# A change to a kernel

A Trainium2 kernel in raw Bass. Each change is traced through the code before it is run; then its result is given, and at the end why.

## The inputs

From the reference program:

~~~python
D_MODEL = 1024
BATCH = 1
SEQ = 1024
DEPTH = 2
GRID_W = 64
CTX_LEN = 256
Q_BLOCK = 128
ROPE_BASE = 10000.0
RMS_EPS = 1e-6
LN_EPS = 1e-5
MLA_HEADS = 8
MLA_Q_LORA = 384
MLA_KV_LORA = 256
MLA_NOPE = 64
MLA_ROPE = 32
MLA_V = 64
MLA_QK = MLA_NOPE + MLA_ROPE
MLA_SCALE = MLA_QK ** -0.5
HEAD_DIM = 64
GQA_HEADS = 8
GQA_KV_HEADS = 2
GQA_GROUP = GQA_HEADS // GQA_KV_HEADS
GQA_SCALE = HEAD_DIM ** -0.5
MIX_WIDTH = MLA_HEADS * MLA_V + GQA_HEADS * HEAD_DIM
IN_SPLITS = (MLA_Q_LORA,
             MLA_Q_LORA + MLA_KV_LORA,
             MLA_Q_LORA + MLA_KV_LORA + MLA_ROPE,
             MLA_Q_LORA + MLA_KV_LORA + MLA_ROPE + GQA_HEADS * HEAD_DIM,
             MLA_Q_LORA + MLA_KV_LORA + MLA_ROPE + (GQA_HEADS + GQA_KV_HEADS) * HEAD_DIM)
IN_COLS = MLA_Q_LORA + MLA_KV_LORA + MLA_ROPE + (GQA_HEADS + 2 * GQA_KV_HEADS) * HEAD_DIM
N_GROUPS = 4
EXPERTS_PER_GROUP = 8
N_EXPERTS = N_GROUPS * EXPERTS_PER_GROUP
TOP_K = 2
D_FF_EXPERT = 512
MOE_BLOCK = 128
def setup_inputs(seed: int = 0) -> dict:
    key = jax.random.key(seed)
    ks = jax.random.split(key, 26)
    f32 = jnp.float32
    L, D = DEPTH, D_MODEL
    def nrm(k, shape, scale):
        return jax.random.normal(k, shape, f32) * scale
    return {
        "x": nrm(ks[0], (BATCH, SEQ, D), 1.0),
        "c": nrm(ks[1], (BATCH, D), 1.0),
        "ctx": nrm(ks[2], (BATCH, CTX_LEN, D), 1.0),
        "c_ctx": nrm(ks[3], (D,), 1.0),
        "w_ada": nrm(ks[4], (L, D, 6 * D), D ** -0.5),
        "b_ada": nrm(ks[5], (L, 6 * D), 0.02),
        "w_in": nrm(ks[6], (L, D, IN_COLS), D ** -0.5),
        "g_q_a": 1.0 + nrm(ks[7], (L, MLA_Q_LORA), 0.02),
        "w_q_b": nrm(ks[8], (L, MLA_Q_LORA, MLA_HEADS * MLA_QK), MLA_Q_LORA ** -0.5),
        "g_kv_a": 1.0 + nrm(ks[9], (L, MLA_KV_LORA), 0.02),
        "w_kv_b": nrm(ks[10], (L, MLA_KV_LORA, MLA_HEADS * (MLA_NOPE + MLA_V)), MLA_KV_LORA ** -0.5),
        "g_gqa_q": 1.0 + nrm(ks[11], (L, HEAD_DIM), 0.02),
        "g_gqa_k": 1.0 + nrm(ks[12], (L, HEAD_DIM), 0.02),
        "w_o": nrm(ks[13], (L, MIX_WIDTH, D), MIX_WIDTH ** -0.5 * BETA),
        "ln1_g": 1.0 + nrm(ks[14], (L, D), 0.02),
        "ln1_b": nrm(ks[15], (L, D), 0.02),
        "w_router_grp": nrm(ks[16], (L, D, N_GROUPS), D ** -0.5),
        "b_router_grp": nrm(ks[17], (L, N_GROUPS), 0.01),
        "w_router_exp": nrm(ks[18], (L, D, N_EXPERTS), D ** -0.5),
        "b_router_exp": nrm(ks[19], (L, N_EXPERTS), 0.01),
        "w_gate": nrm(ks[20], (L, N_EXPERTS, D, D_FF_EXPERT), D ** -0.5),
        "w_up": nrm(ks[21], (L, N_EXPERTS, D, D_FF_EXPERT), D ** -0.5),
        "w_down": nrm(ks[22], (L, N_EXPERTS, D_FF_EXPERT, D), D_FF_EXPERT ** -0.5 * BETA),
        "ln2_g": 1.0 + nrm(ks[23], (L, D), 0.02),
        "ln2_b": nrm(ks[24], (L, D), 0.02),
    }
def setup_inputs(seed=0):
    import zlib
    import numpy as np
    out = dict(_drawn_inputs(seed))
    spreads = {}
    factors = {'ctx': 4.284,
     'g_q_a': 8.0,
     'g_kv_a': 8.0,
     'g_gqa_q': 8.0,
     'g_gqa_k': 8.0,
     'b_router_grp': 8.0,
     'b_router_exp': 6.266}
    for name, (base, spread) in spreads.items():
        noise = np.random.default_rng([zlib.crc32(name.encode()), seed]).standard_normal(out[name].shape)
        drawn = base * np.exp(spread * noise) if base else spread * noise
        out[name] = __import__('jax').numpy.asarray(drawn.astype(out[name].dtype))
    for name, factor in factors.items():
        out[name] = (out[name] * factor).astype(out[name].dtype)
    return out
~~~

## The kernel

This version passes the check below. Parts that the changes do not touch are left out, as marked.

~~~python
import numpy as np
import concourse.bass as bass
from concourse import mybir
from contextlib import ExitStack, contextmanager
F32 = mybir.dt.float32
I32 = mybir.dt.int32
F32R = mybir.dt.float32r
ALU = mybir.AluOpType
ACT = mybir.ActivationFunctionType
AX = mybir.AxisListType
P = 128
D = 1024
SEQ = 1024
CTX = 256
DEPTH = 2
KC = D // P
CT = CTX // P
LT = SEQ // P
NT = CT + LT
# ... lines 20 to 34 left out
NGRP, PER, NE, TOPK, FF = 4, 8, 32, 2, 512
# ... lines 36 to 41 left out
NB = n_blocks(NT)
NJ = NB + NB % 2 + 2
FAR = 1 << 20
class Chain:
    def __init__(self, eng, sem):
        self.eng, self.sem, self.base, self.n = eng, sem, 0, 0
    def start(self, base):
        self.base, self.n = base, 0
    def step(self, ins):
        ins.then_inc(self.sem, 1)
        self.n += 1
        return self.base + self.n
    def link(self, ins):
        self.eng.wait_ge(self.sem, self.step(ins) + 1)
# ... lines 56 to 66 left out
def projections(nc, A, S, C, layer):
# ... lines 68 to 70 left out
    with ExitStack() as cx:
        new_semaphore = cx.enter_context(semaphores(nc))
        def sb(name, shape, dt=F32):
            return cx.enter_context(nc.sbuf_tensor(f"{name}{layer}", shape, dt))
        def sem(name, start=1):
            return new_semaphore(f"{name}{layer}", start)
# ... lines 77 to 84 left out
        hT = sb("hT", [P, KC, P])
# ... lines 86 to 111 left out
        if first_layer:
# ... lines 113 to 119 left out
            ad_small, ad_bias, ad_clear, row_clear, silu_done = sem("ad_small"), sem("ad_bias", 0), sem("ad_clear"), sem("row_clear"), sem("silu_done")
            mod_turned, mod_taken, ad_stored = sem("mod_turned"), sem("mod_taken"), sem("ad_stored")
        w_loaded, x_loaded = sem("w_loaded"), sem("x_loaded")
        prep = sem("prep", 0)
        t_full, freed, hi_done = sem("t_full"), [sem("freed0"), sem("freed1")], sem("hi_done")
# ... lines 125 to 130 left out
        block = cx.enter_context(nc.Block())
# ... lines 132 to 140 left out
        def _(sp):
# ... lines 142 to 170 left out
        def _(pool):
# ... lines 172 to 213 left out
        def _(act):
# ... lines 215 to 307 left out
        def _(dve):
# ... lines 309 to 377 left out
            def ad_take(step):
# ... lines 379 to 381 left out
                row = ad_row[:, bass.ds(step, 1), :].rearrange("p a n -> p (a n)")
# ... lines 383 to 423 left out
        def _(pe):
            ident = C["ident"]
# ... lines 426 to 528 left out
def attention(nc, S, C, layer):
# ... lines 530 to 535 left out
        for half in range(2):
# ... lines 537 to 541 left out
    def place(u):
# ... lines 543 to 563 left out
    turns = list(early)
# ... lines 565 to 579 left out
    with ExitStack() as cx:
        new_semaphore = cx.enter_context(semaphores(nc))
        def sb(n, shape, dt=F32):
            return cx.enter_context(nc.sbuf_tensor(f"at_{n}{layer}", shape, dt))
        def sem(n):
            return new_semaphore(f"at_{n}{layer}", 0)
# ... lines 586 to 601 left out
        k_loaded, g_loaded, v_loaded = [sem(f"k_loaded{s}") for s in range(2)], sem("g_loaded"), sem("v_loaded")
# ... lines 603 to 607 left out
        block = cx.enter_context(nc.Block())
# ... lines 609 to 615 left out
        def _(sp):
# ... lines 617 to 675 left out
        def _(pe):
# ... lines 677 to 701 left out
            def turn(v):
# ... lines 703 to 706 left out
                nc.tensor.transpose(sc[0:2 * na, 1280:1408], nm[:, v % 3, 0:2 * na], C["ident"][:, :]).then_inc(nm_full, 1)
# ... lines 708 to 728 left out
            def values(u, k):
                pair, t0, na, kb, nq = place(u)
                j = AT[u] + k
                if j == 0:
                    pe.wait_ge(v_loaded, 16)
# ... lines 734 to 774 left out
        def _(act):
# ... lines 776 to 784 left out
            def take_values(u):
# ... lines 786 to 789 left out
                nc.scalar.activation(raw[:, u % 2, 0:nq], op[:, 0:nq], ACT.Copy).then_inc(op_taken, 1)
            def take_sums(u):
                nq = U[u][2] * P
                act.wait_ge(r_full, u + 1)
                nc.scalar.activation(den[:, u % 2, 0:nq], op[:, 0:nq], ACT.Copy).then_inc(den_taken, 1)
            def take_row(v):
# ... lines 796 to 800 left out
                nc.scalar.activation(nmT[0:2 * na, n % 2, :], sc[0:2 * na, 1280:1408], ACT.Copy).then_inc(nm_out, 1)
            ones = C["ones"][:, 0:1]
            for s in range(2):
                nc.scalar.activation(km[QK:QK + 1, s, 0].rearrange("p h n -> p (h n)"),
                                     ones[QK:QK + 1, :].to_broadcast([1, 2 * NT * P]), ACT.Copy).then_inc(ones_set, 1)
            nc.scalar.activation(kl[HD:HD + 1, :, :].rearrange("p h n -> p (h n)"),
                                 ones[HD:HD + 1, :].to_broadcast([1, H_KV * NT * P]), ACT.Copy).then_inc(ones_set, 1)
# ... lines 808 to 821 left out
        def _(dve):
            def maximum(v, s):
                kb = U[v][3]
                dve.wait_ge(a_full, A_NO[v, s] + 1)
                nc.vector.tensor_reduce(nm[:, v % 3, s:s + 1], score_bank(A_NO[v, s])[:, 0:kb * P], AX.X, ALU.max, negate=True).then_inc(max_done, 1)
            def accumulate(u, k):
# ... lines 828 to 838 left out
                nc.vector.tensor_tensor(out, before, pt[:, j % PT, :, 0:nq], ALU.add).then_inc(acc_done, 1)
# ... lines 840 to 863 left out
        def _(pool):
            for u in range(len(U)):
                nq = U[u][2] * P
                pool.wait_ge(inv_done, pieces_done(u))
                if u >= 2:
                    pool.wait_ge(o_stored[u % 2], 16 * (u // 2))
                nc.gpsimd.tensor_tensor(ot[:, u % 2, 0:U[u][2], :].rearrange("p a n -> p (a n)"), raw[:, u % 2, 0:nq],
                                        rinv[:, u % 2, 0:nq], ALU.mult).then_inc(ot_ready, 1)
# ... lines 872 to 880 left out
def pool_rstd(nc, pool, C, mv, veps, rstd, mv_ready, eps_done, rstd_ready, t):
    pool.wait_ge(mv_ready, t + 2)
    nc.gpsimd.tensor_tensor(veps[:, :], mv[:, 1:2], C["eps"][:, 15:16], ALU.add).then_inc(eps_done, 1)
    pool.wait_ge(eps_done, t + 2)
    nc.gpsimd.tensor_tensor(rstd[:, :], veps[:, :], C["mhalf"][:, 0:1], ALU.pow).then_inc(rstd_ready, 1)
def mix_and_route(nc, A, S, C, LG, layer, stream):
    first, end = (0, CT) if stream == 0 else (CT, NT)
    n_tiles = end - first
    NR = NGRP + NE
    name = f"{'ctx' if stream == 0 else 'lat'}{layer}"
    with ExitStack() as cx:
        new_semaphore = cx.enter_context(semaphores(nc))
        def sb(n, shape):
            return cx.enter_context(nc.sbuf_tensor(f"mr_{n}_{name}", shape, F32))
        def sem(n, start=1):
            return new_semaphore(f"mr_{n}_{name}", start)
        w_o = sb("w_o", [P, KC, D])
        w_r = sb("w_r", [P, KC, NR])
        b_r = sb("b_r", [P, NR])
        bc = sb("bc", [P, 5, D])
        ot = sb("ot", [P, KC, P])
        xt = sb("xt", [P, D])
        oT = sb("oT", [P, KC, P])
# ... lines 904 to 909 stand in the diff
        veps = sb("veps", [P, 1])
        rstd = sb("rstd", [P, 1])
        filler = sb("filler", [P, 1])
        tp = [cx.enter_context(nc.psum_tensor(f"mr_tp{b}_{name}", [P, 4, P], F32)) for b in range(2)]
        mp = cx.enter_context(nc.psum_tensor(f"mr_mp_{name}", [P, D], F32))
        rp = cx.enter_context(nc.psum_tensor(f"mr_rp_{name}", [P, 512], F32))
        w_loaded, v_loaded, o_loaded, x_loaded = sem("w_loaded"), sem("v_loaded", 0), sem("o_loaded"), sem("x_loaded")
# ... lines 917 to 920 left out
        x1_ready, h_ready, out_stored = sem("x1_ready"), sem("h_ready"), sem("out_stored")
        block = cx.enter_context(nc.Block())
        STEPS = 9
        def row(ap, t):
            return ap.rearrange("(t p) n -> t p n", p=P)[bass.ds(t + first, 1)].rearrange("a p n -> p (a n)")
        @block.sync
        def _(sp):
            def load(t):
                sp.dma_start(ot[:, :, :], S["o_s"][bass.ds(t + first, 1)].rearrange("a p c n -> p (a c) n")).then_inc(o_loaded, 16)
            load(0)
            sp.dma_start(w_o[:, :, :], A["w_o"][layer].rearrange("(a p) n -> p a n", p=P)).then_inc(w_loaded, 16)
            with sp.Fori(1, n_tiles) as t:
                sp.wait_ge(o_taken, t + 1)
                load(t)
        @block.gpsimd
        def _(pool):
            for n, part in enumerate((2, 3, 4)):
                c0 = layer * 6 * D + part * D
# ... lines 939 to 946 stand in the diff
                pool_rstd(nc, pool, C, mv, veps, rstd, mv_ready, eps_done, rstd_ready, t)
        @block.scalar
        def _(act):
            def take_o(t):
                act.wait_ge(o_loaded, 16 * (t + 1) + 1)
                act.wait_ge(mix_full, 2 * t + 1)
                nc.scalar.activation(oT[:, :, :], ot[:, :, :], ACT.Copy).then_inc(o_taken, 1)
            def take_h(t):
                act.wait_ge(t_full, 2 * t + 2)
                nc.scalar.activation(hT[:, 0:4, :], tp[0][:, :, :], ACT.Copy).then_inc(t_act, 1)
            def load_x(t):
# ... lines 958 to 961 left out
                act.dma_start(xt[:, :], src).then_inc(x_loaded, 16)
            def store(t):
                act.wait_ge(x1_ready, t + 2)
                act.dma_start(row(S["x_s"], t), x1[:, :]).then_inc(out_stored, 16)
                act.wait_ge(h_ready, t + 2)
                act.dma_start(row(S["h_s"], t), h[:, :]).then_inc(out_stored, 16)
# ... lines 968 to 979 left out
        def _(pe):
# ... lines 981 to 984 left out
                        ins = nc.tensor.transpose(tp[b][:, k, :], src[:, bass.ts(4 * b + k, P)], C["ident"][:, :])
# ... lines 986 to 995 left out
            def route(t, taken):
                pe.wait_ge(h_ready, t + 2)
# ... lines 998 to 1004 left out
            pe.wait_ge(v_loaded, 144)
# ... lines 1006 to 1012 left out
        def _(dve):
            ch = Chain(dve, steps)
            def take_h(t):
                dve.wait_ge(t_full, 2 * t + 3)
                nc.vector.tensor_copy(hT[:, 4:8, :], tp[1][:, :, :]).then_inc(t_dve, 1)
            def norm(t):
# ... lines 1019 to 1024 left out
                dve.wait_ge(x_loaded, 16 * (t + 1) + 1)
                ch.link(nc.vector.scalar_tensor_tensor(u[:, :], xt[:, :], ALPHA, u[:, :], ALU.mult, ALU.add))
                def rs(ins):
                    ins.then_inc(mv_ready, 1)
                    dve.wait_ge(mv_ready, t + 2)
                    dve.wait_ge(rstd_ready, t + 2)
                    dve.wait_ge(out_stored, 32 * t + 1)
# ... lines 1032 to 1040 stand in the diff
                                                b_r[:, :], ALU.add))
            dve.wait_ge(v_loaded, 144)
            ch.link(nc.vector.tensor_scalar(bc[:, 2, :], bc[:, 2, :], 1.0, None, ALU.add))
            norm(0)
            with dve.Fori(1, n_tiles) as t:
                take_h(t - 1)
# ... lines 1047 to 1052 left out
def routing(nc, S, C, R, layer):
    t0 = 0 if layer < DEPTH - 1 else CT
    nt = NT - t0
    nb = n_blocks(nt)
    MAXB = nt
    with ExitStack() as cx:
        new_semaphore = cx.enter_context(semaphores(nc))
        def sb(n, shape, dt=F32):
# ... lines 1061 to 1068 stand in the diff
        q = sb("q", [P, nt])
        pstar = sb("pstar", [P, nt])
        e2 = sb("e2", [P, nt])
        r = sb("r", [P, nt, PER])
        ex = sb("ex", [P, nt, NGRP])
        ohg = sb("ohg", [P, nt, NGRP])
# ... lines 1075 to 1079 left out
        big = sb("big", [P, NE * max(NE, nj)])
        nbk = sb("nbk", [P, NE])
        endb = sb("endb", [P, NE])
        start = sb("start", [P, NE])
        total = sb("total", [P, NE])
        pos = sb("pos", [P, nt, NE])
# ... lines 1086 to 1092 stand in the diff
        ids = cx.enter_context(nc.psum_tensor(f"rt_ids{layer}", [P, 512], F32))
        pp = cx.enter_context(nc.psum_tensor(f"rt_pp{layer}", [P, 512], F32))
        tt = cx.enter_context(nc.psum_tensor(f"rt_tt{layer}", [P, 512], F32))
        step, shifted, exps = sem("step"), sem("shifted"), sem("exps")
        cnt_ready, prefix_done = sem("cnt_ready"), sem("prefix_done")
        slots_ready, ids_done, tables = sem("slots_ready"), sem("ids_done"), sem("tables")
        block = cx.enter_context(nc.Block())
        LG = R["lg"][:, t0:NT, :]
        @block.sync
        def _(sp):
            for k, tile in T.items():
                sp.dma_start(tile[(slice(None),) * len(tile.shape)], C["dram"][k]).then_inc(tables, 16)
        @block.scalar
        def _(act):
            act.wait_ge(shifted, 2)
            nc.scalar.activation(ex[:, :, :], ex[:, :, :], ACT.Exp).then_inc(exps, 1)
            act.wait_ge(shifted, 3)
            nc.scalar.activation(e2[:, :], e2[:, :], ACT.Exp).then_inc(exps, 1)
        @block.tensor
        def _(pe):
            pe.wait_ge(cnt_ready, 2)
            for j in range(nt):
                for i in range(j):
                    nc.tensor.matmul(pp[:, j * NE:(j + 1) * NE], C["ones"][:, :], cnt[:, i, :], start=(i == 0), stop=False)
                nc.tensor.matmul(pp[:, j * NE:(j + 1) * NE], C["tri"][:, :], cnt[:, j, :], start=(j == 0), stop=True)
            for i in range(nt):
                ins = nc.tensor.matmul(tt[:, 0:NE], C["ones"][:, :], cnt[:, i, :], start=(i == 0), stop=(i == nt - 1))
            ins.then_inc(prefix_done, 1)
            pe.wait_ge(slots_ready, 2)
            for k in range(TOPK):
                for t in range(nt):
                    ins = nc.tensor.matmul(ids[:, 0:nj], at_slot[:, k, t, :], in_step[:, k, t, :],
                                           start=(k == 0 and t == 0), stop=(k == TOPK - 1 and t == nt - 1))
            ins.then_inc(ids_done, 1)
        @block.vector
        def _(dve):
# ... lines 1129 to 1140 left out
            dve.wait_ge(tables, 16 * len(T) + 1)
            ch.link(V.tensor_reduce(m[:, :], lg, AX.X, ALU.max))
            V.tensor_tensor(ex[:, :, :], lg, wide(m[:, :], NGRP), ALU.subtract).then_inc(shifted, 1)
# ... lines 1144 to 1150 left out
            V.tensor_tensor(e2[:, :], m2[:, :], m1[:, :], ALU.subtract).then_inc(shifted, 1)
# ... lines 1152 to 1156 left out
            V.tensor_tensor(cnt[:, :, :], e_of[0], e_of[1], ALU.add).then_inc(cnt_ready, 1)
# ... lines 1158 to 1172 left out
            ch.link(V.tensor_tensor(b3, nbk[:, :].unsqueeze(1).to_broadcast([P, NE, NE]), T["upto"][:, :, :], ALU.mult))
# ... lines 1174 to 1177 left out
                                    start[:, :].unsqueeze(1).to_broadcast([P, nt, NE]), ALU.add))
            for k in range(TOPK):
                ch.link(V.tensor_tensor(cnt[:, :, :], pos[:, :, :], e_of[k], ALU.mult))
                ch.link(V.tensor_reduce(dest[:, k, :], cnt[:, :, :], AX.X, ALU.add))
            ch.link(V.tensor_copy(desti[:, :, :], dest[:, :, :]))
            ch.link(V.tensor_single_scalar(desti[:, :, :], desti[:, :, :], P - 1, ALU.bitwise_and))
# ... lines 1184 to 1200 stand in the diff
            ch.link(V.tensor_scalar(nobody[:, :], ids[:, 0:nj], 0.0, float(FAR), ALU.is_equal, ALU.mult))
            ch.link(V.scalar_tensor_tensor(R["dst"][:, 0:nj], ids[:, 0:nj], -1.0, nobody[:, :], ALU.add, ALU.add))
            ch.link(V.tensor_single_scalar(R["src"][:, 0:nj], R["dst"][:, 0:nj], 1, ALU.arith_shift_right))
def experts(nc, A, S, C, R, layer):
    nb = n_blocks(NT if layer < DEPTH - 1 else LT)
    turns = (nb + 1) // 2
# ... lines 1207 to 1290 stand in the diff
                if k == 0:
                    pe.wait_ge(x_loaded[u], 16 * loads)
                for c in range(4):
                    ins = nc.tensor.transpose(tx[k][:, c, :], xb[:, u, bass.ts(4 * k + c, P)], C["ident"][:, :])
# ... lines 1295 to 1315 stand in the diff
                for u in range(2):
                    b = 2 * i + u
# ... lines 1318 to 1385 stand in the diff
            for p in range(4):
                low(0, 0, p)
            with dve.Fori(0, turns) as i:
# ... lines 1389 to 1402 stand in the diff
def combine(nc, A, S, C, R, layer, out):
    last = layer == DEPTH - 1
    t0 = CT if last else 0
    nt = NT - t0
    with ExitStack() as cx:
        new_semaphore = cx.enter_context(semaphores(nc))
        def sb(n, shape):
            return cx.enter_context(nc.sbuf_tensor(f"cb_{n}{layer}", shape, F32))
        def sem(n, start=1):
            return new_semaphore(f"cb_{n}{layer}", start)
        y = sb("y", [P, nt, TOPK, D])
        bc = sb("bc", [P, 4, D])
# ... lines 1415 to 1422 left out
        gathered, w_loaded, x_loaded = [sem(f"gathered{t}", 0) for t in range(nt)], sem("w_loaded"), sem("x_loaded")
        steps, mv_ready, eps_done, rstd_ready = sem("steps"), sem("mv_ready"), sem("eps_done"), sem("rstd_ready")
        x_used, x2_ready, out_stored = sem("x_used"), sem("x2_ready"), sem("out_stored")
        block = cx.enter_context(nc.Block())
        STEPS = 7
        @block.gpsimd
        def _(pool):
            for t in range(nt):
                pool_rstd(nc, pool, C, mv, veps, rstd, mv_ready, eps_done, rstd_ready, t)
        @block.sync
        def _(sp):
            c0 = layer * 6 * D + 5 * D
            ys = S["y_s"].rearrange("(t p k) n -> t p k n", p=P, k=TOPK)
            sp.dma_start(y[:, 0], ys[t0]).then_inc(gathered[0], 16)
            sp.dma_start(bc[:, 0, :], S["ada"][0, c0:c0 + D].partition_broadcast(P)).then_inc(w_loaded, 16)
            sp.dma_start(bc[:, 1, :], S["ada"][1, c0:c0 + D].partition_broadcast(P)).then_inc(w_loaded, 16)
            sp.dma_start(bc[:, 2, :], A["ln2_g"][layer].partition_broadcast(P)).then_inc(w_loaded, 16)
            sp.dma_start(bc[:, 3, :], A["ln2_b"][layer].partition_broadcast(P)).then_inc(w_loaded, 16)
            xs = S["x_s"].rearrange("(t p) n -> t p n", p=P)
            dst = (out[0] if last else S["x_s"]).rearrange("(t p) n -> t p n", p=P)
            for t in range(1, nt):
                sp.dma_start(y[:, t], ys[t + t0]).then_inc(gathered[t], 16)
            with sp.Fori(0, nt) as t:
                sp.wait_ge(x_used, t + 1)
                sp.dma_start(xt[:, :], xs[bass.ds(t + t0, 1)].rearrange("a p n -> p (a n)")).then_inc(x_loaded, 16)
                sp.wait_ge(x2_ready, t + 2)
                sp.dma_start(dst[bass.ds(t, 1)].rearrange("a p n -> p (a n)"), x2[:, :]).then_inc(out_stored, 16)
            sp.wait_ge(out_stored, 16 * nt + 1)
        @block.vector
        def _(dve):
            ch = Chain(dve, steps)
            dve.wait_ge(w_loaded, 65)
            for gate, first, n in ((0, 0, CT), (1, CT, LT)):
                if last and gate == 0:
                    continue
                done = 0 if last else first
                for i in range(n):
                    t = i + done
                    dve.wait_ge(gathered[t], 16)
                    ch.start((i + done) * STEPS)
                    dve.wait_ge(x2_ready, t + 1)
                    w = [R["wt"][:, k, bass.ds(t, 1)] for k in range(TOPK)]
                    ya, yc = (y[:, t, k, :] for k in range(TOPK))
                    ch.link(nc.vector.tensor_scalar(u[:, :], ya, w[0], None, ALU.mult))
                    ch.link(nc.vector.scalar_tensor_tensor(u[:, :], yc, w[1], u[:, :], ALU.mult, ALU.add))
                    ch.link(nc.vector.tensor_tensor(u[:, :], u[:, :], bc[:, gate, :], ALU.mult))
                    dve.wait_ge(x_loaded, 16 * (t + 1) + 1)
                    nc.vector.scalar_tensor_tensor(u[:, :], xt[:, :], ALPHA, u[:, :], ALU.mult, ALU.add).then_inc(x_used, 1)
                    dve.wait_ge(x_used, t + 2)
                    def rs(ins):
                        ins.then_inc(mv_ready, 1)
                        dve.wait_ge(mv_ready, t + 2)
                        dve.wait_ge(rstd_ready, t + 2)
                        dve.wait_ge(out_stored, 16 * t + 1)
                        return rstd[:, 0:1]
                    norm_steps(nc, dve, ch, u, stats, mv, rs, bc[:, 2, :], bc[:, 3, :], x2[:, :], filler[:, :]).then_inc(x2_ready, 1)
                    assert ch.n == STEPS
CONSTS = ("ident", "tri", "ones", "mhalf", "eps")
def backbone(nc, A, consts, out, stop=None):
    S = {}
    def dram(name, shape):
# ... lines 1484 to 1493 left out
    dram("y_s", [NT * P * TOPK, D])
    with ExitStack() as cx:
        C = {k: cx.enter_context(nc.sbuf_tensor(f"c_{k}", list(consts[k].shape), F32)) for k in CONSTS}
        C["dram"] = consts
        R = {"lg": cx.enter_context(nc.sbuf_tensor("logits", [P, NT, NGRP + NE], F32)),
# ... lines 1499 to 1504 stand in the diff
            @block.sync
            def _(sp):
                for k in CONSTS:
                    n = len(consts[k].shape)
                    at = (slice(None),) * n
                    sp.dma_start(C[k][at], consts[k]).then_inc(loaded, 16)
                sp.wait_ge(loaded, 16 * len(CONSTS))
        for layer in range(DEPTH):
# ... lines 1513 to 1534 left out
def constants():
# ... lines 1536 to 1539 left out
    c["eps"] = np.full((P, 16), RMS_EPS, f)
    c["eps"][:, 15] = LN_EPS
    def all_rows(v):
        return np.ascontiguousarray(np.broadcast_to(np.asarray(v, f), (P,) + np.shape(v)))
    c["rev"] = all_rows(np.arange(PER, 0, -1))
# ... lines 1545 to 1550 stand in the diff
    e = np.arange(NE)
    c["upto"] = all_rows(e[:, None] >= e[None, :])
    pos = np.arange(SEQ)
    rc = np.stack([pos // GRID_W, pos % GRID_W]).astype(f)
    for name, dim in (("rope_mla", ROPE), ("rope_gqa", HD)):
        half = dim // 2
# ... lines 1557 to 1567 left out
def kernel(**inputs):
# ... lines 1569 to 1571 left out
    arrays, A, consts = {}, {}, {}
    for name in _INS:
        a = np.ascontiguousarray(inputs[name])
        arrays[f"in_{name}"] = a
        A[name] = nc.dram_tensor(f"in_{name}", a.shape, mybir.dt.from_np(a.dtype), kind="ExternalInput").ap()
    for name, a in constants().items():
        arrays[f"const_{name}"] = a
        consts[name] = nc.dram_tensor(f"const_{name}", a.shape, F32, kind="ExternalInput").ap()
# ... lines 1580 to 1583 left out
~~~

## The check

Each version is built for the chip and then run in the instruction-level simulator with its race detector on. The run must end, and the outputs must be finite and agree with the reference within bounds. A version can fail by a data race, a semaphore race, a deadlock, NaN or inf, wrong values, a read of memory that it has not written, or a refusal by the build. The simulator fills memory that was never written with NaN and refuses most reads of bytes that still belong to an earlier tile.

## Change 1, to the kernel above

~~~diff
--- before.py
+++ after.py
@@ -904,6 +904,7 @@
         u = sb("u", [P, D])
         x1 = sb("x1", [P, D])
         h = sb("h", [P, D])
+        hs = sb("hs", [P, D])
         hT = sb("hT", [P, KC, P])
         stats = sb("stats", [P, 2, 6])
         mv = sb("mv", [P, 2])
@@ -939,8 +940,8 @@
                 pool.dma_start(bc[:, n, :], S["ada"][stream, c0:c0 + D].partition_broadcast(P)).then_inc(v_loaded, 16)
             pool.dma_start(bc[:, 3, :], A["ln1_g"][layer].partition_broadcast(P)).then_inc(v_loaded, 16)
             pool.dma_start(bc[:, 4, :], A["ln1_b"][layer].partition_broadcast(P)).then_inc(v_loaded, 16)
-            pool.dma_start(w_r[:, :, 0:NGRP], A["w_router_grp"][layer].rearrange("(a p) n -> p a n", p=P)).then_inc(v_loaded, 16)
-            pool.dma_start(w_r[:, :, NGRP:NR], A["w_router_exp"][layer].rearrange("(a p) n -> p a n", p=P)).then_inc(v_loaded, 16)
+            pool.dma_start(w_r[:, :, 0:NGRP], A["w_router_grp"][layer].rearrange("(p a) n -> p a n", a=KC)).then_inc(v_loaded, 16)
+            pool.dma_start(w_r[:, :, NGRP:NR], A["w_router_exp"][layer].rearrange("(p a) n -> p a n", a=KC)).then_inc(v_loaded, 16)
             pool.dma_start(b_r[:, 0:NGRP], A["b_router_grp"][layer].partition_broadcast(P)).then_inc(v_loaded, 16)
             pool.dma_start(b_r[:, NGRP:NR], A["b_router_exp"][layer].partition_broadcast(P)).then_inc(v_loaded, 16)
             with pool.Fori(0, n_tiles) as t:
@@ -1032,9 +1033,10 @@
                     return rstd[:, 0:1]
                 norm_steps(nc, dve, ch, u, stats, mv, rs, bc[:, 3, :], bc[:, 4, :], x1[:, :], filler[:, :]).then_inc(x1_ready, 1)
                 dve.wait_ge(x1_ready, t + 2)
-                ch.link(nc.vector.tensor_tensor(h[:, :], x1[:, :], bc[:, 2, :], ALU.mult))
+                ch.link(nc.vector.tensor_tensor(hs[:, :], x1[:, :], bc[:, 2, :], ALU.mult))
                 assert ch.n == STEPS - 1
-                nc.vector.tensor_tensor(h[:, :], h[:, :], bc[:, 1, :], ALU.add).then_inc(h_ready, 1)
+                nc.vector.tensor_tensor(h[:, :].rearrange("p (a q) -> p q a", a=KC), hs[:, :].rearrange("p (q a) -> p q a", a=KC),
+                                        bc[:, 1, :].rearrange("p (q a) -> p q a", a=KC), ALU.add).then_inc(h_ready, 1)
             def logits(t):
                 dve.wait_ge(r_full, t + 2)
                 ch.step(nc.vector.tensor_tensor(LG[:, bass.ds(t + first, 1), :].rearrange("p a n -> p (a n)"), rp[:, 0:NR],
@@ -1061,8 +1063,8 @@
             return cx.enter_context(nc.sbuf_tensor(f"rt_{n}{layer}", shape, dt))
         def sem(n, start=1):
             return new_semaphore(f"rt_{n}{layer}", start)
-        T = {k: sb(f"t_{k}", list(C["dram"][k].shape)) for k in ("rev", "edges", "upto", "step_no", "slot", "row")}
-        nj = nb + 3
+        T = {k: sb(f"t_{k}", list(C["dram"][k].shape)) for k in ("rev", "edges", "upto", "odd", "half", "step_no", "slot", "place", "row")}
+        nj = nb + nb % 2 + 2
         m = sb("m", [P, nt])
         m1 = sb("m1", [P, nt])
         m2 = sb("m2", [P, nt])
@@ -1086,7 +1088,10 @@
         dest = sb("dest", [P, TOPK, nt])
         desti = sb("desti", [P, TOPK, nt], I32)
         off = sb("off", [P, TOPK, nt])
+        steps_half = sb("steps_half", [P, 1])
+        first = sb("first", [P, nj])
         expert = sb("expert", [P, nj])
+        again = sb("again", [P, nj])
         at_slot = sb("at_slot", [P, TOPK, nt, P])
         in_step = sb("in_step", [P, TOPK, nt, nj])
         nobody = sb("nobody", [P, nj])
@@ -1184,17 +1189,29 @@
             ch.link(V.tensor_copy(off[:, :, :], desti[:, :, :]))
             ch.link(V.tensor_tensor(dest[:, :, :], dest[:, :, :], off[:, :, :], ALU.subtract))
             filled = endb[:, NE - 1:NE]
+            ch.link(V.tensor_tensor(again[:, :], T["step_no"][:, 0:nj], filled.to_broadcast([P, nj]), ALU.is_lt))
+            b2 = again[:, :].rearrange("p (j s) -> p s j", s=2)[:, 0, :]
+            ch.link(V.tensor_reduce(steps_half[:, :], b2, AX.X, ALU.add))
+            ch.link(V.scalar_tensor_tensor(first[:, :], T["odd"][:, 0:nj], steps_half[:, 0:1], T["half"][:, 0:nj], ALU.mult, ALU.add))
+            ch.link(V.tensor_tensor(again[:, :], T["step_no"][:, 0:nj], filled.to_broadcast([P, nj]), ALU.is_ge))
+            ch.link(V.scalar_tensor_tensor(first[:, :], again[:, :], float(FAR), first[:, :], ALU.mult, ALU.add))
             V.tensor_tensor(at_slot[:, :, :, :], off[:, :, :].unsqueeze(3).to_broadcast([P, TOPK, nt, P]),
                             T["slot"][:, :].unsqueeze(1).unsqueeze(1).to_broadcast([P, TOPK, nt, P]), ALU.is_equal)
             ch.link(V.tensor_tensor(in_step[:, :, :, :], dest[:, :, :].unsqueeze(3).to_broadcast([P, TOPK, nt, nj]),
-                                    T["step_no"][:, 0:nj].unsqueeze(1).unsqueeze(1).to_broadcast([P, TOPK, nt, nj]), ALU.is_equal))
+                                    first[:, :].unsqueeze(1).unsqueeze(1).to_broadcast([P, TOPK, nt, nj]), ALU.is_equal))
             V.tensor_tensor(in_step[:, :, :, :], in_step[:, :, :, :],
                             T["row"][:, :, t0:NT].unsqueeze(3).to_broadcast([P, TOPK, nt, nj]), ALU.mult).then_inc(slots_ready, 1)
             b3 = big[:, 0:NE * nj].rearrange("p (b e) -> p b e", e=NE)
             ch.link(V.tensor_tensor(b3, endb[:, :].unsqueeze(1).to_broadcast([P, nj, NE]),
-                                    T["step_no"][:, 0:nj].unsqueeze(2).to_broadcast([P, nj, NE]), ALU.is_le))
+                                    first[:, :].unsqueeze(2).to_broadcast([P, nj, NE]), ALU.is_le))
             ch.link(V.tensor_reduce(expert[:, :], b3, AX.X, ALU.add))
-            ch.link(V.tensor_scalar(expert[:, :], expert[:, :], float(NE - 1), None, ALU.min))
+            ch.link(V.tensor_scalar(expert[:, :], expert[:, :], float(NE - 1), float(layer * NE), ALU.min, ALU.add))
+            ch.link(V.tensor_tensor(nobody[:, 2:nj], expert[:, 2:nj], expert[:, 0:nj - 2], ALU.is_equal))
+            ch.link(V.tensor_tensor(again[:, 2:nj], again[:, 2:nj], nobody[:, 2:nj], ALU.add))
+            ch.link(V.tensor_scalar(again[:, :], again[:, :], float(FAR), None, ALU.mult))
+            ch.link(V.scalar_tensor_tensor(again[:, :], expert[:, :], float(2 * P), again[:, :], ALU.mult, ALU.add))
+            for k in range(2):
+                ch.step(V.tensor_scalar(R["wi"][:, k, 0:nj], again[:, :], T["place"][:, k:k + 1], None, ALU.add))
             ch.step(V.tensor_scalar(R["blk"][:, 0:1], filled, 1.0 / P, None, ALU.mult))
             ch.step(V.tensor_copy(R["blk"][:, 1:nj + 1], expert[:, :]))
             dve.wait_ge(ids_done, 2)
@@ -1207,84 +1224,79 @@
     FC = FF // P
     PK = 4
     LO0 = 5
+    PIECES, USES = 6, 5
     with ExitStack() as cx:
         new_semaphore = cx.enter_context(semaphores(nc))
         def sb(n, shape, dt=F32):
             return cx.enter_context(nc.sbuf_tensor(f"ex_{n}{layer}", shape, dt))
         def sem(n, start=1):
             return new_semaphore(f"ex_{n}{layer}", start)
-        wr = sb("wr", [P, 2, 4, PK, FF])
+        wr = sb("wr", [P, 2, PIECES, PK, FF])
         wh = sb("wh", [P, 4, PK, FF], F32R)
         wl = sb("wl", [P, 4, PK, FF], F32R)
-        wd = sb("wd", [P, 2, FC, D])
         xb = sb("xb", [P, 2, D])
         xh = sb("xh", [P, KC, P], F32R)
         xl = sb("xl", [P, KC, P], F32R)
         sg = sb("sg", [P, FF])
-        hm = sb("hm", [P, FF])
-        hT = sb("hT", [P, FC, P])
+        hm = sb("hm", [P, FC, P])
+        hh = sb("hh", [P, FC, P], F32R)
+        hl = sb("hl", [P, FC, P], F32R)
         y = sb("y", [P, 2, D])
         tx = [cx.enter_context(nc.psum_tensor(f"ex_tx{b}_{layer}", [P, 4, P], F32)) for b in range(2)]
         th = [cx.enter_context(nc.psum_tensor(f"ex_th{b}_{layer}", [P, 4, P], F32)) for b in range(2)]
         gp = cx.enter_context(nc.psum_tensor(f"ex_gp{layer}", [P, FF], F32))
         vp = cx.enter_context(nc.psum_tensor(f"ex_vp{layer}", [P, FF], F32))
         yp = cx.enter_context(nc.psum_tensor(f"ex_yp{layer}", [P, D], F32))
-        raw_full = [[sem(f"raw_full{u}{p}") for p in range(4)] for u in range(2)]
-        d_loaded = [sem(f"d_loaded{u}") for u in range(2)]
+        raw_full = [[sem(f"raw_full{u}{p}", 0) for p in range(PIECES)] for u in range(2)]
         x_loaded = [sem(f"x_loaded{u}", 0) for u in range(2)]
         hi_done, lo_done, piece_used = sem("hi_done"), sem("lo_done", LO0), sem("piece_used")
         x_turned, xh_done, xl_done = sem("x_turned"), sem("xh_done"), sem("xl_done")
-        silu_done, hm_ready, h_turned, hT_ready = sem("silu_done"), sem("hm_ready"), sem("h_turned"), sem("hT_ready")
-        y_full, y_out, y_stored, y_left = sem("y_full", 3), sem("y_out", 2), sem("y_stored", 0), sem("y_left", 2)
+        silu_done, hm_ready, h_turned, hh_done, hl_done = sem("silu_done"), sem("hm_ready"), sem("h_turned"), sem("hh_done"), sem("hl_done")
+        y_full, y_out, y_stored, y_left = sem("y_full"), sem("y_out", 2), sem("y_stored", 0), sem("y_left", 2)
         x_cleared = sem("x_cleared")
         block = cx.enter_context(nc.Block())
         def filled(eng):
             return eng.value_load(R["blk"][0:1, 0:1], min_val=1, max_val=nb)
-        @block.sync
-        def _(sp):
-            def expert_of(b):
-                return sp.value_load(R["blk"][0:1, bass.ds(b + 1, 1)], min_val=0, max_val=NE - 1)
-            def piece(e, u, p):
-                w = A["w_gate" if p < 2 else "w_up"][layer][bass.ds(e, 1)].rearrange("e (a p) n -> p (e a) n", p=P)
-                sp.dma_start(wr[:, u, p], w[:, (p % 2) * PK:(p % 2 + 1) * PK, :]).then_inc(raw_full[u][p], 16)
-            n = filled(sp)
-            e = expert_of(0)
-            for p in range(4):
-                piece(e, 0, p)
-            with sp.Fori(0, turns) as i:
-                for u in range(2):
-                    b = 2 * i + u
-                    with sp.If(b < n):
-                        e = expert_of(b)
-                        sp.wait_ge(y_full, 2 * b + 1)
-                        sp.dma_start(wd[:, u], A["w_down"][layer][bass.ds(e, 1)].rearrange("e (a p) n -> p (e a) n", p=P)).then_inc(d_loaded[u], 16)
-                        e = expert_of(b + 1)
-                        for p in range(4):
-                            sp.wait_ge(lo_done, 4 * b + p + LO0 - 3)
-                            piece(e, 1 - u, p)
         @block.gpsimd
         def _(pool):
             def rows_in(u, b):
                 pool.indirect_dma_start(xb[:, u, :], None, S["h_s"][:, :], bass.IndirectOffsetOnAxis(R["src"][:, b:b + 1], 0),
                                         bounds_check=NT * P - 1, oob_is_err=False).then_inc(x_loaded[u], 16)
+            def piece(u, b, p):
+                w = A["w_gate" if p < 2 else "w_up" if p < 4 else "w_down"]
+                w = w.rearrange("l e (r a) n -> (l e r) (a n)", r=2 * P)
+                pool.indirect_dma_start(wr[:, u, p].rearrange("p a n -> p (a n)"), None, w,
+                                        bass.IndirectOffsetOnAxis(R["wi"][:, p % 2, b:b + 1], 0),
+                                        bounds_check=DEPTH * NE * 2 * P - 1, oob_is_err=False).then_inc(raw_full[u][p], 16)
             n = filled(pool)
             nc.gpsimd.memset(xb[:, :, :], 0.0).then_inc(x_cleared, 1)
             pool.wait_ge(x_cleared, 2)
             for u in range(2):
                 rows_in(u, u)
-            pool.wait_ge(x_turned, 3)
-            rows_in(0, 2)
+                for p in range(PIECES):
+                    piece(u, u, p)
             for b in range(nb):
                 u = b % 2
                 with pool.If(b < n):
+                    pool.wait_ge(x_turned, 2 * b + 3)
+                    rows_in(u, b + 2)
+                    for p in range(PIECES):
+                        pool.wait_ge(lo_done, PIECES * b + p + LO0 + 1)
+                        piece(u, b + 2, p)
                     pool.wait_ge(y_out, 2 * b + 4)
                     pool.indirect_dma_start(S["y_s"][:, :], bass.IndirectOffsetOnAxis(R["dst"][:, b:b + 1], 0), y[:, u, :], None,
                                             bounds_check=TOPK * NT * P - 1, oob_is_err=False).then_inc(y_stored, 16)
-                    pool.wait_ge(x_turned, 2 * b + 5)
-                    rows_in(1 - u, b + 3)
-                    pool.wait_ge(y_stored, 16 * (b + 1))
-                    pool.wait_ge(x_loaded[1 - u], 16 * (b // 2 + 2 + u))
-                    pool.sem_inc(y_left, 1)
+        @block.sync
+        def _(sp):
+            n = filled(sp)
+            for b in range(nb):
+                u = b % 2
+                with sp.If(b < n):
+                    for p in range(PIECES):
+                        sp.wait_ge(raw_full[u][p], 16 * (b // 2 + 2))
+                    sp.wait_ge(x_loaded[u], 16 * (b // 2 + 2))
+                    sp.wait_ge(y_stored, 16 * (b + 1))
+                    sp.sem_inc(y_left, 1)
         @block.tensor
         def _(pe):
             def turn_x(u, loads, k):
@@ -1295,21 +1307,42 @@
                 ins.then_inc(x_turned, 1)
             def turn_h(b, k):
                 pe.wait_ge(hm_ready, 2 * b + k + 2)
-                for c in range(2):
-                    ins = nc.tensor.transpose(th[k][:, c, :], hm[:, bass.ts(2 * k + c, P)], C["ident"][:, :])
+                for c in range(2 * k, 2 * k + 2):
+                    ins = nc.tensor.transpose(th[k][:, c % 2, :], hm[:, c, :], C["ident"][:, :])
                 ins.then_inc(h_turned, 1)
-            def product(out, b, p0):
+            def product(out, b, u, p0):
                 for k in range(KC):
                     p, j = p0 + k // PK, k % PK
+                    q = (2 * u + p) % 4
                     if j == 0:
-                        pe.wait_ge(lo_done, 4 * b + p + 1 + LO0)
-                    nc.tensor.matmul(out[:, :], xh[:, k, :], wh[:, p, j, :], start=(k == 0), stop=False)
-                    nc.tensor.matmul(out[:, :], xh[:, k, :], wl[:, p, j, :], start=False, stop=False)
-                    ins = nc.tensor.matmul(out[:, :], xl[:, k, :], wh[:, p, j, :], start=False, stop=(k == KC - 1))
+                        pe.wait_ge(lo_done, PIECES * b + p + 1 + LO0)
+                    nc.tensor.matmul(out[:, :], xh[:, k, :], wh[:, q, j, :], start=(k == 0), stop=False)
+                    nc.tensor.matmul(out[:, :], xh[:, k, :], wl[:, q, j, :], start=False, stop=False)
+                    ins = nc.tensor.matmul(out[:, :], xl[:, k, :], wh[:, q, j, :], start=False, stop=(k == KC - 1))
                     if j == PK - 1:
                         ins.then_inc(piece_used, 1)
+            def down(b, u, k):
+                q = (2 * u + 4 + k) % 4
+                pe.wait_ge(lo_done, PIECES * b + 4 + k + 1 + LO0)
+                pe.wait_ge(hh_done, 2 * b + k + 2)
+                W = [w[:, q].rearrange("p a n -> p (a n)").rearrange("p (c n) -> p c n", c=2) for w in (wh, wl)]
+                for m in range(2):
+                    if k == 0:
+                        pe.wait_ge(y_out, 2 * b + m + 1)
+                    out = yp[:, m * 512:(m + 1) * 512]
+                    cols = slice(m * 512, (m + 1) * 512)
+                    for c in range(2):
+                        nc.tensor.matmul(out, hh[:, 2 * k + c, :], W[0][:, c, cols], start=(k == 0 and c == 0), stop=False)
+                        nc.tensor.matmul(out, hh[:, 2 * k + c, :], W[1][:, c, cols], start=False, stop=False)
+                    if m == 0:
+                        pe.wait_ge(hl_done, 2 * b + k + 2)
+                    for c in range(2):
+                        ins = nc.tensor.matmul(out, hl[:, 2 * k + c, :], W[0][:, c, cols], start=False, stop=(k == 1 and c == 1))
+                    if k == 1:
+                        ins.then_inc(y_full, 1)
+                    elif m == 1:
+                        ins.then_inc(piece_used, 1)
             n = filled(pe)
-            pe.wait_ge(y_left, 2)
             turn_x(0, 1, 0)
             turn_x(0, 1, 1)
             with pe.Fori(0, turns) as i:
@@ -1318,68 +1351,73 @@
                     with pe.If(b < n):
                         pe.wait_ge(xl_done, 2 * b + 3)
                         pe.wait_ge(silu_done, b + 1)
-                        product(gp, b, 0)
+                        product(gp, b, u, 0)
                         pe.wait_ge(hm_ready, 2 * b + 1)
-                        product(vp, b, 2)
+                        product(vp, b, u, 2)
                         turn_x(1 - u, i + 1 + u, 0)
                         turn_h(b, 0)
                         turn_x(1 - u, i + 1 + u, 1)
                         turn_h(b, 1)
-                        pe.wait_ge(d_loaded[u], 16 * (i + 1) + 1)
-                        for m in range(2):
-                            pe.wait_ge(y_out, 2 * b + m + 1)
-                            for c in range(FC):
-                                if m == 0 and c % 2 == 0:
-                                    pe.wait_ge(hT_ready, 2 * b + c // 2 + 2)
-                                ins = nc.tensor.matmul(yp[:, m * 512:(m + 1) * 512], hT[:, c, :], wd[:, u, c, m * 512:(m + 1) * 512],
-                                                       start=(c == 0), stop=(c == FC - 1))
-                            ins.then_inc(y_full, 1)
+                        down(b, u, 0)
+                        down(b, u, 1)
         @block.scalar
         def _(act):
             def take_x(b, k):
                 act.wait_ge(x_turned, 2 * b + k + 2)
                 nc.scalar.activation(xh[:, 4 * k:4 * k + 4, :], tx[k][:, :, :], ACT.Copy).then_inc(xh_done, 1)
-            def high(u, loads, used, p):
-                act.wait_ge(raw_full[u][p], 16 * loads + 1)
+            def high(u, p, loads, used):
+                q = (2 * u + p) % 4
+                act.wait_ge(raw_full[u][p], 16 * loads)
                 if used is not None:
-                    act.wait_ge(piece_used, used + p)
-                nc.scalar.activation(wh[:, p], wr[:, u, p], ACT.Copy).then_inc(hi_done, 1)
+                    act.wait_ge(piece_used, used)
+                nc.scalar.activation(wh[:, q], wr[:, u, p], ACT.Copy).then_inc(hi_done, 1)
             def take_h(b, k):
                 act.wait_ge(h_turned, 2 * b + k + 2)
-                nc.scalar.activation(hT[:, 2 * k:2 * k + 2, :], th[k][:, 0:2, :], ACT.Copy).then_inc(hT_ready, 1)
+                nc.scalar.activation(hh[:, 2 * k:2 * k + 2, :], th[k][:, 0:2, :], ACT.Copy).then_inc(hh_done, 1)
+            def out(b, u, m):
+                act.wait_ge(y_full, 2 * b + m + 2)
+                nc.scalar.activation(y[:, u, m * 512:(m + 1) * 512], yp[:, m * 512:(m + 1) * 512], ACT.Copy).then_inc(y_out, 1)
             n = filled(act)
             take_x(0, 0)
             take_x(0, 1)
             for p in range(4):
-                high(0, 1, None, p)
+                high(0, p, 1, None)
             with act.Fori(0, turns) as i:
                 for u in range(2):
                     b = 2 * i + u
                     with act.If(b < n):
-                        act.wait_ge(piece_used, 4 * b + 3)
+                        used = USES * b + 2
+                        high(u, 4, i + 1, used)
+                        act.wait_ge(piece_used, used + 1)
                         act.wait_ge(hm_ready, 2 * b + 1)
                         nc.scalar.activation(sg[:, :], gp[:, :], ACT.Silu).then_inc(silu_done, 1)
-                        high(1 - u, i + 1 + u, 4 * b + 2, 0)
-                        high(1 - u, i + 1 + u, 4 * b + 2, 1)
+                        high(u, 5, i + 1, used + 1)
+                        high(1 - u, 0, i + 1 + u, used + 2)
                         take_x(b + 1, 0)
                         take_h(b, 0)
                         take_x(b + 1, 1)
                         take_h(b, 1)
-                        high(1 - u, i + 1 + u, 4 * b + 2, 2)
-                        high(1 - u, i + 1 + u, 4 * b + 2, 3)
+                        high(1 - u, 1, i + 1 + u, used + 3)
+                        high(1 - u, 2, i + 1 + u, used + 4)
                         act.wait_ge(y_left, b + 1)
-                        for m in range(2):
-                            act.wait_ge(y_full, 2 * b + m + 4)
-                            nc.scalar.activation(y[:, u, m * 512:(m + 1) * 512], yp[:, m * 512:(m + 1) * 512], ACT.Copy).then_inc(y_out, 1)
+                        out(b, u, 0)
+                        act.wait_ge(y_full, 2 * b + 3)
+                        high(1 - u, 3, i + 1 + u, None)
+                        out(b, u, 1)
         @block.vector
         def _(dve):
             def rest_x(b, k):
                 dve.wait_ge(xh_done, 2 * b + k + 2)
                 nc.vector.tensor_tensor(xl[:, 4 * k:4 * k + 4, :], tx[k][:, :, :], xh[:, 4 * k:4 * k + 4, :].bitcast(F32),
                                         ALU.subtract).then_inc(xl_done, 1)
+            def rest_h(b, k):
+                dve.wait_ge(hh_done, 2 * b + k + 2)
+                nc.vector.tensor_tensor(hl[:, 2 * k:2 * k + 2, :], th[k][:, 0:2, :], hh[:, 2 * k:2 * k + 2, :].bitcast(F32),
+                                        ALU.subtract).then_inc(hl_done, 1)
             def low(b, u, p):
-                dve.wait_ge(hi_done, 4 * b + p + 2)
-                nc.vector.tensor_tensor(wl[:, p], wr[:, u, p], wh[:, p].bitcast(F32), ALU.subtract).then_inc(lo_done, 1)
+                q = (2 * u + p) % 4
+                dve.wait_ge(hi_done, PIECES * b + p + 2)
+                nc.vector.tensor_tensor(wl[:, q], wr[:, u, p], wh[:, q].bitcast(F32), ALU.subtract).then_inc(lo_done, 1)
             n = filled(dve)
             rest_x(0, 0)
             rest_x(0, 1)
@@ -1389,14 +1427,18 @@
                 for u in range(2):
                     b = 2 * i + u
                     with dve.If(b < n):
-                        low(b + 1, 1 - u, 0)
-                        dve.wait_ge(piece_used, 4 * b + 5)
+                        low(b, u, 4)
+                        low(b, u, 5)
+                        dve.wait_ge(piece_used, USES * b + 5)
                         dve.wait_ge(silu_done, b + 2)
                         for k in range(2):
-                            half = slice(k * 2 * P, (k + 1) * 2 * P)
-                            nc.vector.tensor_tensor(hm[:, half], sg[:, half], vp[:, half], ALU.mult).then_inc(hm_ready, 1)
+                            S2, V2 = (t[:, :].rearrange("p (q c) -> p c q", c=FC)[:, 2 * k:2 * k + 2, :] for t in (sg, vp))
+                            nc.vector.tensor_tensor(hm[:, 2 * k:2 * k + 2, :], S2, V2, ALU.mult).then_inc(hm_ready, 1)
                         rest_x(b + 1, 0)
+                        rest_h(b, 0)
                         rest_x(b + 1, 1)
+                        rest_h(b, 1)
+                        low(b + 1, 1 - u, 0)
                         low(b + 1, 1 - u, 1)
                         low(b + 1, 1 - u, 2)
                         low(b + 1, 1 - u, 3)
@@ -1499,6 +1541,7 @@
              "wt": cx.enter_context(nc.sbuf_tensor("weights", [P, TOPK, NT], F32)),
              "src": cx.enter_context(nc.sbuf_tensor("row_from", [P, NJ], I32)),
              "dst": cx.enter_context(nc.sbuf_tensor("row_to", [P, NJ], I32)),
+             "wi": cx.enter_context(nc.sbuf_tensor("piece_of", [P, 2, NJ], I32)),
              "blk": cx.enter_context(nc.sbuf_tensor("blocks", [P, NJ + 1], I32))}
         loaded = cx.enter_context(nc.semaphore("consts_loaded"))
         with nc.Block() as block:
@@ -1545,6 +1588,9 @@
     c["edges"] = all_rows(P * np.arange(NT))
     step = np.arange(NJ)
     c["step_no"] = all_rows(P * step)
+    c["odd"] = all_rows(P * (step % 2))
+    c["half"] = all_rows(P * (step // 2))
+    c["place"] = (2 * i[:, None] + np.arange(2)).astype(f)
     c["slot"] = all_rows(i)
     tok = P * np.arange(NT) + i[:, None]
     c["row"] = (TOPK * tok[:, None, :] + np.arange(TOPK)[:, None] + 1).astype(f)
~~~

### Trace

1. The diff by hunk.
   - `mix_and_route`: new `hs` [P, D]; router weights go to feature order `(p a)`; `h` is written through a permuting view.
   - `routing`: tables `odd`, `half`, `place`; `nj = nb + nb % 2 + 2`; tiles `steps_half`, `first`, `again`; step order `first`; index table `R["wi"]`.
   - `experts`, buffers: `wr` has 6 pieces, `wd` is gone, and `hh`/`hl` replace `hT`.
   - `experts`, queues: weight loads move from sync to gpsimd as indirect DMAs, and the waits before `y_left` move from gpsimd to sync.
   - `experts`, engines: `wh`/`wl` become a ring of 4 with `q = (2u+p)%4`; `USES = 5`; `down`, `rest_h` and strided `hm` are new.
   - `backbone` and `constants`: `wi`, `odd`, `half`, `place`.

2. Do the permutations agree? `h` position a*128+q receives `hs` feature 8q+a, so a transposed chunk k holds feature 8q+k on partition q. The router's `"(p a) n -> p a n"` gives 8p+a. A gate piece uses row index expert*256 + 2q + h, with four source rows per index, giving 8q+4h+a, which is chunk 4h+a. All three agree.

3. The down side: `w_down` has 512 rows, so a = 2 for r = 256, and ff = 4q+2h+a. `hm[:, 2k:2k+2, :]` reads `"p (q c) -> p c q"`, feature 4q+c with c = 2k+a. `hh[:, 2k+c]` meets `W[..][:, c]`. Each piece is 2048 floats for both matrices, and the row total is 2*32*256 = 16384, matching the bound. These agree too.

4. Is `hs` overwritten while the add still reads it? The next tile's `rs` waits `out_stored` at 32t+1. That store followed `act.wait_ge(h_ready, t + 2)`, which the add itself increments. Ordered.

5. Routing: nj is even, so `"p (j s) -> p s j"` divides. With n filled steps, `steps_half` = ceil(n/2); even step j takes block j//2 and odd j takes ceil(n/2)+j//2, a bijection over the n blocks. Steps past `filled` gain FAR, match no `dest`, and get `ids` 0, hence an out-of-bounds `dst`.
   `again` marks dead steps or an expert equal to that of j-2; the index is then above 16383 and the piece is skipped while `wr[u]` still holds that expert. The largest value is near 2*2^20 + 16384, below 2^24, so the arithmetic is exact. Steps 0 and 1 always load, as 20 or more blocks are filled. `rows_in(u, b + 2)` reaches nb+1, below nj.

6. Space: old `wr` + `wd` = 65536 + 32768 = 98304 bytes; new `wr` = 2*6*8192 = 98304. Growth is `hh` + `hl` - `hT` = 2048. `experts` totals 196608 bytes, plus a few KiB of globals, below the roughly 208 KiB that the Trainium skill's SBUF page gives as usable.

7. The ring: piece number g = 6b+p overwrites the slot of g-4. `piece_used` starts at 1 and gains 5 per block.
   - p=4 waits 5b+2 (piece 0), p=5 waits 5b+3 (piece 1).
   - The next block's pieces 0, 1, 2 wait 5b+4, 5b+5, 5b+6, for pieces 2, 3, 4.
   - Its piece 3 waits `y_full` at 2b+3, which both `down(b, u, 1)` halves give, for piece 5.
   `lo_done` starts at 5; `product` waits 6b+p+6, exactly its own piece. The reload of `wr[u]` waits the same count, after both readers.

8. Could the reordering deadlock? Block 0 on ScalarE: high 4 needs piece 0 multiplied, then SiLU, high 5, and high of next 0 at count 4 (piece 2). VectorE: lows 4 and 5 (`hi_done` 6, 7), `hm` at count 5, then rest_x/rest_h alternating as PE's turn_x/turn_h and ScalarE's take_x/take_h do. PE `down` finds `lo_done` 10 and 11. ScalarE's next-2 at count 6 needs `down(0,0,0)`, which needs only `hl_done` from `rest_h(0,0)`. `y_left` starts at 2, enough for blocks 0 and 1. No cycle; block 2's need for 3 comes from sync's block 0, whose DMAs were all issued in gpsimd's iteration 0.

9. PSUM: `yp` halves are two banks, each opened once with `start`. `down(b, .., 0)` waits `y_out` 2b+m+1, which is the previous `out`. `th[k]` is rewritten after `hl_done` was awaited. `tx` is rewritten after `xl_done` 2b+3. ScalarE and VectorE read `th[k]` in turn through `hh_done`. No bank conflict appears.

10. Removed waits: gpsimd used to execute `pool.wait_ge(y_stored, 16 * (b + 1))` before going to the next block, so only one scatter was in flight on `y_stored`. Now gpsimd only issues it, and sync executes `sp.wait_ge(y_stored, 16 * (b + 1))`. Can scatter b+1 be issued while scatter b is in flight?

11. Scatter b+1 waits `y_out` at 2b+6, thus ScalarE's `out(b+1, ...)`, which waited `y_left` at b+2. With start 2 that means b sync increments: blocks 0..b-1. Scatter b is not among them. For b=0: scatter 1 needs `y_left` >= 2, true from the start. No other wait of gpsimd's iteration b+1 (`x_turned`, `lo_done`, `y_out`) depends on scatter b's completion; the piece and row DMAs that it waits through were issued before that scatter.

12. So two scatters may be outstanding on the one `y_stored`. The wait for 16 can be met by a mixture of increments from scatters 0 and 1. The Trainium skill's DMA page says two in-flight DMAs sharing a semaphore can satisfy the earlier count before the earlier transfer has landed, and that order on a queue is not completion order. Sync would then raise `y_left` while scatter 0 may still read `y[:, 0]`. No wait of sync closes this. `o_stored[u % 2]` and `gathered[t]` show one semaphore per in-flight transfer elsewhere.

13. The other semaphores filled from gpsimd: `raw_full[u][p]` and `x_loaded[u]` get a second load only after `lo_done` or `x_turned`, which follow a wait for the first. They hold one transfer each.

14. Weighing: the arithmetic, layout, ring and space hold. The one break is the shared `y_stored` with two scatters in flight, met at the first blocks. The forecast is a semaphore race on the sync wait; the remaining doubt is whether the simulator treats one queue's scatters as completing in order.

Verdict before the run: it fails with a semaphore race (chance of passing: 30 in 100).

### Result

The version failed with a semaphore race.

~~~text
SemaphoreRace: SP (I-9002) waits for semaphore $128 ex_y_stored0 >= 16, which can be met by Pool (I-7180) (incremented it to 16) and also by Pool (I-7216) (incremented it to 32): on hardware the wait may pass after either.
~~~

## Trying a fix

Step 12 found it: SP's wait for `ex_y_stored0 >= 16` can pass on Pool's scatter 0, counted to 16, or scatter 1, counted to 32. Making gpsimd await scatter b-1 before scatter b orders each later increment after the counted ones and leaves weight loads ahead.

~~~diff
--- before.py
+++ after.py
@@ -1285,4 +1285,6 @@
                         piece(u, b + 2, p)
                     pool.wait_ge(y_out, 2 * b + 4)
+                    if b > 0:
+                        pool.wait_ge(y_stored, 16 * b)
                     pool.indirect_dma_start(S["y_s"][:, :], bass.IndirectOffsetOnAxis(R["dst"][:, b:b + 1], 0), y[:, u, :], None,
                                             bounds_check=TOPK * NT * P - 1, oob_is_err=False).then_inc(y_stored, 16)
~~~

Scatter b is issued only after the 16 * b increments of the earlier scatters, so only one is in flight and SP's count cannot be met by a mixture. Scatter b-1 was issued an iteration earlier and needs nothing later, so no cycle arises. No space is added. Writes to `y_s` are serial as before the change. The remaining doubt is a fault in the new ring or weight layout that the first message hid. Chance of passing: 82 in 100.

The patched version passed the check.

The pass confirms that the mixed count is gone and that no second fault shows in the simulator; the patched version was not run on a chip. The patch cures the race but orders more than needed: scatters from the two halves of `y` never overlap, and gpsimd again waits on `y_stored`, now one block late and after the loads for step b + 2. Step 13 leaves no further place to mend.

## Why change 1 failed

The deciding rule is on the Trainium skill's DMA page: two in-flight DMAs on one semaphore can satisfy the first's count with a mixture of engine completions. Before the change, gpsimd's own `pool.wait_ge(y_stored, 16 * (b + 1))` stood between one scatter and the next.

A chip could raise `y_left` early (not run).

The trace in hindsight. The forecast was right. Steps 10 to 12 decided it: the moved wait, scatter b+1 needing only b sync increments, and the mixed count on `y_stored`. Their numbers recount correctly.

Step 5 is false in "20 or more blocks are filled": the last layer routes 8 tiles, and 8*128*2/128 gives 16 blocks at least; steps 0 and 1 still load. Step 8 is false in "needs only `hl_done`": `down(0, 0, 0)` also waits for `lo_done` >= 10, `hh_done` >= 2, and `y_out` >= 1 and 2.

The result settles step 14's doubt: the checker does not take one queue's scatters as finishing in order. The patched version's pass supports the closures on layout, ring, space and deadlock under the simulator.

To carry over. When a DMA's completion wait moves from the queue that issues it to another engine, check whether the next DMA on the same semaphore can now be issued before the first completes. If so, and a wait counts only the first of them, either give each in-flight slot its own semaphore, as the Trainium skill's DMA page states, or order the next DMA after the increments that the wait counts, or after the wait itself, for instance by a wait on the issuing queue.
